# A change to a kernel

A Trainium2 kernel in raw Bass. Each change is traced through the code before it is run; then its result is given, and at the end why.

## The inputs

From the reference program:

~~~python
D_MODEL = 1024
BATCH = 1
SEQ = 512
DEPTH = 1
DEC_BATCH = 8
DEC_SEQ = 1
PAST_LEN = 4096
PAGE_SIZE = 128
GDN_HEADS = 4
GDN_DK = 128
GDN_DV = 128
CONV_W = 4
CHUNK = 64
MLA_HEADS = 4
Q_LORA = 384
KV_LORA = 256
QK_NOPE = 128
QK_ROPE = 64
V_HEAD = 128
ROPE_THETA = 10000.0
Q_BLOCK = 128
MEM_TOKENS = 256
MEM_HEADS = 4
MEM_HD = 128
D_FF = -(-8 * D_MODEL // (3 * 256)) * 256
EPS = 1e-6
GDN_QK = GDN_HEADS * GDN_DK
GDN_V = GDN_HEADS * GDN_DV
CONV_DIM = 2 * GDN_QK + GDN_V
MLA_QDIM = MLA_HEADS * (QK_NOPE + QK_ROPE)
MLA_KVDIM = MLA_HEADS * (QK_NOPE + V_HEAD)
MLA_SCALE = (QK_NOPE + QK_ROPE) ** -0.5
MEM_DIM = MEM_HEADS * MEM_HD
MIX_OUT = GDN_V + MLA_HEADS * V_HEAD
IN_SPLITS = (CONV_DIM, CONV_DIM + GDN_V, CONV_DIM + GDN_V + GDN_HEADS,
             CONV_DIM + GDN_V + 2 * GDN_HEADS, CONV_DIM + GDN_V + 2 * GDN_HEADS + Q_LORA)
IN_DIM = IN_SPLITS[-1] + KV_LORA + QK_ROPE
kernel_name = 'hybrid_gdn_mla_mem_decoder_step'
F32 = jnp.float32
~~~

The reference program's inputs, by name, type and shape:

~~~text
x_prompt: float32 [1, 512, 1024]
x_sample: float32 [8, 1, 1024]
cache_mla_ckv: float32 [1, 320, 128, 256]
cache_mla_kpe: float32 [1, 320, 128, 64]
cache_mem_k: float32 [1, 8, 256, 4, 128]
cache_mem_v: float32 [1, 8, 256, 4, 128]
state_gdn_S: float32 [1, 8, 4, 128, 128]
state_gdn_conv: float32 [1, 8, 3, 1536]
page_table: int32 [8, 32]
mem_prompt: float32 [1, 256, 1024]
norm_mix_g: float32 [1, 1024]
w_in: float32 [1, 1024, 2760]
gdn_conv_w: float32 [1, 4, 1536]
gdn_A_log: float32 [1, 4]
gdn_dt_bias: float32 [1, 4]
gdn_out_norm_g: float32 [1, 128]
mla_q_a_norm_g: float32 [1, 384]
mla_w_q_b: float32 [1, 384, 768]
mla_kv_a_norm_g: float32 [1, 256]
mla_w_kv_b: float32 [1, 256, 1024]
mla_qn_nope_g: float32 [1, 128]
mla_qn_rope_g: float32 [1, 64]
mla_kn_nope_g: float32 [1, 128]
mla_kn_rope_g: float32 [1, 64]
w_mix_out: float32 [1, 1024, 1024]
norm_mem_g: float32 [1, 1024]
mem_wq: float32 [1, 1024, 512]
mem_wk: float32 [1, 1024, 512]
mem_wv: float32 [1, 1024, 512]
mem_wo: float32 [1, 512, 1024]
mem_qn_g: float32 [1, 128]
mem_kn_g: float32 [1, 128]
norm_ffn_g: float32 [1, 1024]
ffn_w_gate: float32 [1, 1024, 2816]
ffn_w_up: float32 [1, 1024, 2816]
ffn_w_down: float32 [1, 2816, 1024]
~~~

## The kernel

This version passes the check below. Parts that the changes do not touch are left out, as marked.

~~~python
import concourse.bass as bass
from concourse import mybir
from contextlib import ExitStack
import numpy as np
F32 = mybir.dt.float32
F32R = mybir.dt.float32r
I32 = mybir.dt.int32
ALU = mybir.AluOpType
ACT = mybir.ActivationFunctionType
AX = mybir.AxisListType.X
RMAX = bass.bass_isa.ReduceOp.max
P = 128
DM = 1024
KD = DM // P
T = 512
# ... lines 16 to 21 stand in the diff
CH = 64
NCH = T // CH
CONV = 3 * H * HD
NCC = CONV // P
TAPS = 4
QL = 384
KL = 256
RO = 64
HALF = RO // 2
PAGES = 32
# ... lines 32 to 34 left out
FF = 2816
NF = FF // P
EPS = 1e-6
NEG = -1e30
MLA_SCALE = (HD + RO) ** -0.5
MEM_SCALE = HD ** -0.5
LEVELS = 6
TAIL = 2 * H + QL + KL + RO
C_ID, C_ONE, C_CAUS, C_TRI, C_STR, C_LVL = 0, 128, 256, 384, 448, 512
# ... lines 44 to 77 left out
    def __init__(self, eng, sem, at=0):
        self.eng, self.sem, self.n = eng, sem, at
# ... lines 80 to 90 left out
def build_in(nc, io, ctx):
    names = {}
    def sem(name):
        if name not in names:
            names[name] = nc.alloc_semaphore(name=name)
        return names[name]
# ... lines 97 to 102 left out
    bank = [ctx.enter_context(nc.psum_tensor(f"bank{i}", [P, 512], F32)) for i in range(8)]
    def b3(i, n, w, p=P, at=0):
        return bank[i][0:p, at:at + n * w].rearrange("p (n w) -> p n w", n=n)
    con = sb("con", [P, C_ALL])
    ident = con[:, C_ID:C_ID + P]
# ... lines 108 to 116 left out
    yT = sb("yT", [P, 2 * H, TA])
    table = sb("table", [1, NB * PAGES], I32)
    zS = sb("zS", [P, H, TA])
    small = sb("small", [P, 64])
    ARENA = 43300
    arena = sb("arena", [P, ARENA])
    arena_base = nc.sbuf_base - 4 * ARENA
    def rounded(name, off, n):
        assert off + n <= ARENA, name
        return nc.alloc_sbuf_tensor_at(name, [P, n], F32R, offset=arena_base + 4 * off)
# ... lines 127 to 143 left out
    A_HT = 0
    A_X = 4160
    A_XN = 9280
    A_RING = 11328
    A_TAILW = 15424
    A_QKV = 21120
    A_QKVS = 27300
    A_QA = 27396
    A_KV = 29316
# ... lines 153 to 158 stand in the diff
    A_CT = 5400
    A_K = 6440
    A_SQ = 9000
    A_ROT = 12840
    A_WKT = 15424
# ... lines 164 to 169 left out
    qps = keep[0:RO, 64:96].rearrange("p (b h) -> p b h", b=NB)
# ... lines 171 to 179 left out
    hT = at(A_HT, KD, TA)
# ... lines 181 to 183 left out
    y_t = io["y_prompt"].rearrange("o (t p) d -> (o t) p d", p=P)
    y_s = io["y_sample"].rearrange("b o d -> (b o) d")
    w_in = io["w_in"].rearrange("o (k p) n -> p (o k) n", p=P)
# ... lines 187 to 190 left out
    def norm_transpose(tag, xs, gain, dst, ready, extra_sync=None):
# ... lines 192 to 197 left out
        with nc.Block() as block:
            if extra_sync:
                @block.sync
                def _(sp):
                    extra_sync(sp)
            @block.scalar
            def _(act):
                st = Steps(act, sem(f"nt_act_{tag}"))
                for i, (x, rows, loaded) in enumerate(xs):
                    if loaded is not None:
                        act.wait_ge(loaded, 16)
                    st(nc.scalar.activation(squares[0:rows, :], x[0:rows, :], ACT.Square, accum_out=ssq[0:rows, i:i + 1]))
                    st(nc.scalar.activation(ssq[0:rows, i:i + 1], ssq[0:rows, i:i + 1], ACT.Ln, scale=1.0 / DM, bias=eps[0:rows, :]))
                    nc.scalar.activation(rstd[0:rows, i:i + 1], ssq[0:rows, i:i + 1], ACT.Exp, scale=-0.5).then_inc(s_rs, 1)
            @block.vector
            def _(dve):
# ... lines 214 to 216 left out
                def evacuate(i):
                    rows = xs[i][1]
                    for half in range(2):
                        dve.wait_ge(s_tr, 2 * i + half + 1)
                        nc.vector.tensor_tensor(dst[:, 4 * half:4 * half + 4, i * P:i * P + rows],
                                                b3(2 * (i % 2) + half, 4, P)[:, :, 0:rows],
                                                col(gain[:, 4 * half:4 * half + 4], P, 4, rows), ALU.mult).then_inc(s_ev, 1)
                for i, (x, rows, loaded) in enumerate(xs):
# ... lines 225 to 228 left out
                    if i >= 1:
                        evacuate(i - 1)
                evacuate(n - 1)
            @block.tensor
            def _(pe):
                if ready is not None:
                    pe.wait_ge(*ready)
                for i, (x, rows, loaded) in enumerate(xs):
                    pe.wait_ge(s_xn, i + 1)
                    for half in range(2):
                        if i >= 2:
                            pe.wait_ge(s_ev, 2 * (i - 2) + half + 1)
                        for k in range(4):
                            last = nc.tensor.transpose(b3(2 * (i % 2) + half, 4, P)[:, k, 0:rows],
                                                       xn[0:rows, i % 2, (4 * half + k) * P:(4 * half + k + 1) * P],
                                                       ident[0:rows, 0:rows])
                        last.then_inc(s_tr, 1)
    eps = sb("eps", [P, 1])
    sq_scratch = {}
    xt = at(A_X, NTA, DM)
# ... lines 249 to 256 stand in the diff
        @block.vector
        def _(dve):
            nc.vector.memset(eps[:], EPS).then_inc(eps_set, 1)
            nc.vector.memset(keep[:], 0.0).then_inc(eps_set, 1)
            nc.vector.memset(at(A_QKV, NCC, TAPS - 1 + T)[:, :, 0:TAPS - 1], 0.0).then_inc(eps_set, 1)
    def stage1_loads(sp):
        for t in range(NT):
            sp.dma_start(xt[:, t, :], x_t[t, :, :]).then_inc(x_in[t], 16)
            if t == 0:
# ... lines 266 to 274 stand in the diff
                             (g_qn, "mla_qn_nope_g", 1), (g_kn, "mla_kn_nope_g", 1), (g_mq, "mem_qn_g", 1),
                             (g_out, "gdn_out_norm_g", 1)):
            sp.dma_start(dst, gain_col(name, n), allow_slow_non_contiguous=True).then_inc(small_in, 16)
        for dst, name in ((r_kv, "mla_kv_a_norm_g"), (r_qr, "mla_qn_rope_g"), (r_kr, "mla_kn_rope_g"),
                          (r_mk, "mem_kn_g"), (r_qn, "mla_qn_nope_g"), (r_kn, "mla_kn_nope_g"), (r_mq, "mem_qn_g")):
            sp.dma_start(dst, gain_row(name)).then_inc(small_in, 16)
# ... lines 281 to 287 left out
    norm_transpose("mix", tiles, g_mix, hT, (con_in, 32), stage1_loads)
    qkv = at(A_QKV, NCC, TAPS - 1 + T)
    qkvs = at(A_QKVS, NCC, NB)
    zraw = at(A_Z, H, TA)
    tailw = at(A_TAILW, KD, TAIL)
    qa = at(A_QA, NTA, QL)
    kv = at(A_KV, NTA, KL + RO)
    ba = at(A_BA, NCH + 1, 2 * H)
# ... lines 296 to 364 stand in the diff
    kk = at(A_K, NTA, H * HD)
    qnT = at(A_QNT, H, TA)
    qpT = at(A_QPT, H, TA, p=RO)
    knT = at(A_KNT, H, T)
    vP = at(A_V, NT, H * HD)
    kpT = at(A_QA, T, p=RO)
# ... lines 371 to 379 left out
    WIDTH = [QL, KL, RO, HD, RO, HD]
    with nc.Block() as block:
        @block.scalar
        def _(act):
            st = Steps(act, sem("s3_act"))
            for n, (m, w) in enumerate(zip(NORMS, WIDTH)):
                act.wait_ge(s3_ss, n + 1)
                st(nc.scalar.activation(stats[:, 32:32 + m], stats[:, 0:m], ACT.Ln, scale=1.0 / w, bias=eps[:]))
                nc.scalar.activation(stats[:, 64:64 + m], stats[:, 32:32 + m], ACT.Exp, scale=-0.5).then_inc(s3_rs, 1)
        @block.vector
        def _(dve):
            st = Steps(dve, sem("s3_dve"))
            done = [0]
            def rms(v, m, w):
                s = scr[:, 0:m * w].rearrange("p (m w) -> p m w", m=m)
                st(nc.vector.tensor_tensor(s, v, v, ALU.mult))
                nc.vector.tensor_reduce(stats[:, 0:m], s, AX, ALU.add).then_inc(s3_ss, 1)
# ... lines 397 to 399 left out
            def rope(v, m, cos, sin):
                x1, x2 = v[:, :, :, 0:HALF], v[:, :, :, HALF:RO]
# ... lines 402 to 412 left out
            rms(qa, NTA, QL).then_inc(s3_qa, 1)
# ... lines 414 to 417 left out
            rope(kv[:, :, KL:KL + RO].unsqueeze(2), 1, angles(C_COS, 1), angles(C_SIN, 1)).then_inc(s3_c, 1)
            for k in range(3):
                dve.wait_ge(s3_t, k + 1)
                nc.vector.tensor_scalar(qaT[:, k, 0:T], bank[k][:], g_qa[:, k:k + 1], None, ALU.mult).then_inc(s3_e, 1)
            for k in range(2):
                dve.wait_ge(s3_t, 3 + k + 1)
                nc.vector.tensor_copy(cT[:, k, 0:T], bank[3 + k][:]).then_inc(s3_e, 1)
            dve.wait_ge(s3_t, 7)
            nc.vector.tensor_tensor(qaT[:, :, T:TA], b3(7, 3, NB), col(g_qa, P, 3, NB), ALU.mult)
            nc.vector.tensor_copy(cT[:, :, T:TA], b3(7, 2, NB, at=24)).then_inc(s3_e, 1)
# ... lines 428 to 430 left out
            for n, (kind, t, a) in enumerate(PRODUCTS):
# ... lines 432 to 434 left out
                if kind == "q":
                    dst = q[0:rows, t * H + 2 * a:t * H + 2 * a + 2, :].rearrange("p h w -> p (h w)")
# ... lines 437 to 469 left out
            nc.vector.tensor_copy(qpT[:, :, T:TA], b3(7, H, NB, p=RO, at=64)).then_inc(s3_e, 1)
            for h in range(H):
                dve.wait_ge(s3_t, 9 + 3 * h)
                nc.vector.tensor_scalar(qnT[:, h, 0:T], bank[3][:], g_qn, None, ALU.mult).then_inc(s3_e, 1)
                dve.wait_ge(s3_t, 10 + 3 * h)
                nc.vector.tensor_copy(qpT[:, h, 0:T], bank[4][0:RO, :]).then_inc(s3_e, 1)
                dve.wait_ge(s3_t, 11 + 3 * h)
                nc.vector.tensor_scalar(knT[:, h, :], bank[6][:], g_kn, None, ALU.mult).then_inc(s3_e, 1)
            for a in range(2):
                dve.wait_ge(s3_t, 9 + 3 * H + a)
                nc.vector.tensor_copy(wkT[:, 4 * a:4 * a + 4, :], b3(a, 4, P)).then_inc(s3_e, 1)
            dve.wait_ge(s3_e, 7 + 3 * H + 2)
            qg = scr[:, 1024:1056].rearrange("p (h b) -> p h b", h=H)
            nc.vector.tensor_scalar(qg, qnT[:, :, T:TA], g_kn, None, ALU.mult).then_inc(s3_q, 1)
# ... lines 484 to 488 left out
        def _(pe):
            pe.wait_ge(s3_qa, 1)
            def turn(dst, src, rows):
                return nc.tensor.transpose(dst, src, ident[0:rows, 0:rows])
# ... lines 493 to 559 left out
        def _(sp):
            sp.wait_ge(s3_c, 1)
            for o, (lo, w) in (("ckv", (0, KL)), ("kpe", (KL, RO))):
                sp.dma_start(io["p_" + o].rearrange("o b (t p) w -> p (o b t) w", p=P), kv[:, 0:NT, lo:lo + w]).then_inc(sem("out3"), 16)
                sp.dma_start(io["s_" + o].rearrange("o b s w -> (o b s) w"), kv[0:NB, NT, lo:lo + w]).then_inc(sem("out3"), 16)
            sp.wait_ge(sem("out3"), 64)
    def attention(tag, qT_of, kT_of, v_of, keys_of, scale, dst_of, rope_of=None, causal=False, base=0):
# ... lines 567 to 573 left out
        with nc.Block() as block:
# ... lines 575 to 608 left out
            def _(act):
                for n in range(n_items + 1):
# ... lines 611 to 618 left out
                    if m >= 0:
# ... lines 620 to 623 left out
                        nc.scalar.activation(probT[:, m % 2, 0:nk], bank[2 + m % 2][:, 0:nk], ACT.Copy).then_inc(a_pte, 1)
# ... lines 625 to 664 left out
    beta, gate, bexp, edec, etail = (gs(n) for n in range(5))
# ... lines 666 to 680 left out
    with nc.Block() as block:
        @block.sync
        def _(sp):
            sp.dma_start(cw48, io["gdn_conv_w"].rearrange("o w (c p) -> (o w c) p", p=P)).then_inc(f_in, 16)
            sp.dma_start(cprev, io["state_gdn_conv"].rearrange("o b w c -> (o b w) c")).then_inc(f_in, 16)
            sp.dma_start(io["s_conv"][0, :, 0:TAPS - 2, :], io["state_gdn_conv"][0, :, 1:TAPS - 1, :]).then_inc(f_out, 16)
            sp.wait_ge(f_ev, 8)
            sp.dma_start(io["p_conv"].rearrange("o b w c -> (o b w) c"), cvo).then_inc(f_out, 16)
            sp.dma_start(io["s_conv"][0, :, TAPS - 2, :], cso).then_inc(f_out, 16)
            sp.wait_ge(f_out, 48)
        @block.tensor
        def _(pe):
            pe.wait_ge(f_in, 32)
            nc.tensor.transpose(bank[0][:, 0:TAPS * NCC], cw48, ident[0:TAPS * NCC, 0:TAPS * NCC]).then_inc(f_pe, 1)
# ... lines 695 to 841 left out
    WQ = 2 * HD + 2 * H
# ... lines 843 to 877 left out
        sem(f"gdn_{x}") for x in ("chunk", "k_turned", "k_scaled", "v_turned", "v_scaled", "products", "masked", "levels", "first",
                                  "level_m", "level_d", "w", "w_taken", "v_new", "v_new_taken", "q_state", "q_state_scaled",
                                  "attn_v", "out_rstd", "out_squares", "out_normed", "k_v", "state", "out_turned", "out"))
# ... lines 881 to 888 left out
    PV_PER = 4
# ... lines 890 to 895 left out
    with nc.Block() as block:
        @block.sync
        def _(sp):
            sp.wait_ge(p_w, 1)
            sp.dma_start(qpair[0:RO, :, 0, :], qps).then_inc(sem("pair_in"), 16)
            sp.dma_start(qpair[RO:P, :, 1, :], qps).then_inc(sem("pair_in"), 16)
            sp.wait_ge(sem("pair_in"), 32)
        @block.vector
        def _(dve):
            st = Steps(dve, sem("prelude_dve"))
            nc.vector.memset(qpair, 0.0).then_inc(p_w, 1)
            for k in range(2):
                raw = w3[:, k, :, :]
# ... lines 909 to 926 left out
        def _(act):
            act.sem_inc(p_qa, 1)
            act.sem_inc(p_qb, 1)
        @block.tensor
        def _(pe):
            pe.sem_inc(p_kb, PAGE_CREDIT)
            pe.sem_inc(b_pv, 1)
            pe.sem_inc(g_qs, 1)
    with nc.Block() as block:
        @block.sync
        def _(sp):
            with sp.Fori(0, NB // 2) as i:
                for r in range(2):
                    sp.wait_ge(b_pv, 2 * i + (r + 1))
                    for g in range(PAGES // GROUP):
                        for n in range(g * GROUP, (g + 1) * GROUP):
                            phys = sp.value_load(table[0:1, bass.ds(i * (2 * PAGES) + (r * PAGES + n), 1)], min_val=0,
                                                 max_val=io["cache_mla_ckv"].shape[1] - 1)
                            sp.dma_start(cpage[r][:, n, :], io["cache_mla_ckv"][0, bass.ds(phys, 1), :, :].rearrange("a p c -> (a p) c")).then_inc(c_in[r][g], 16)
                            sp.dma_start(kpage[r][:, n, :], io["cache_mla_kpe"][0, bass.ds(phys, 1), :, :].rearrange("a p c -> (a p) c")).then_inc(c_in[r][g], 16)
        @block.tensor
        def _(pe):
# ... lines 949 to 958 left out
            def page_products(i, r, n):
# ... lines 960 to 965 left out
                cols = slice(0, 2 * HD + H) if r == 0 else slice(H, WQ)
# ... lines 967 to 975 left out
            def values(m, q, part):
                lo, hi = part * PV_PER, min((part + 1) * PV_PER, PAGES + 1)
# ... lines 978 to 1262 left out
    A_X2, A_H2 = 0, 5120
    x2 = at(A_X2, NTA, DM)
    hT2 = at(A_H2, KD, TA)
# ... lines 1266 to 1280 left out
    z6 = {n: sem(f"s6_{n}") for n in ("spread", "spread_done", "kv", "delta", "turned", "blocks", "outer", "updated", "o", "o2", "o_sq",
                                      "o_rs", "denominators", "latent", "mla", "out")}
    with nc.Block() as block:
        @block.sync
        def _(sp):
# ... lines 1286 to 1288 left out
            for t in range(NT):
                sp.dma_start(x2[:, t, :], x_t[t, :, :]).then_inc(x_back, 16)
            sp.dma_start(x2[0:NB, NT, :], x_s).then_inc(x_back, 16)
# ... lines 1292 to 1295 left out
        def _(pe):
# ... lines 1297 to 1307 left out
            last.then_inc(z6["kv"], 1)
            pe.wait_ge(z6["delta"], 1)
            nc.tensor.transpose(bank[3][0:SB, 0:P], dT6, ident)
            nc.tensor.transpose(bank[3][0:SB, P:2 * P], kq[:, 0, :], ident).then_inc(z6["turned"], 1)
# ... lines 1312 to 1323 left out
        def _(act):
            act.wait_ge(z6["o_sq"], 1)
            st = Steps(act, sem("s6_act"))
            st(nc.scalar.activation(s6, bank[2][:, 128:128 + SB], ACT.Ln, scale=1.0 / HD, bias=eps[:]))
            nc.scalar.activation(s6, s6, ACT.Exp, scale=-0.5).then_inc(z6["o_rs"], 1)
        @block.vector
        def _(dve):
# ... lines 1331 to 1354 left out
            dve.wait_ge(z6["kv"], 1)
# ... lines 1356 to 1361 left out
            for n in range(SB):
                dve.wait_ge(z6["outer"], n + 1)
                nc.vector.scalar_tensor_tensor(gst[:, n, :], gst[:, n, :], bcg[:, 1, n:n + 1], bank[4 + n % 4][:, 0:P],
                                               ALU.mult, ALU.add).then_inc(z6["updated"], 1)
# ... lines 1366 to 1371 left out
    def project(tag, lhs, w, nk, w_in_, extra_sync=None):
        done, taken = sem(f"{tag}_product"), sem(f"{tag}_added")
        pieces = [(t, a) for t in range(NTA) for a in range(2)]
        with nc.Block() as block:
            if extra_sync:
                @block.sync
                def _(sp):
                    extra_sync(sp)
# ... lines 1380 to 1391 left out
            def _(dve):
                dve.wait_ge(x_back, 16 * NTA)
                for n, (t, a) in enumerate(pieces):
                    rows = P if t < NT else NB
                    dve.wait_ge(done, n + 1)
                    nc.vector.tensor_tensor(x2[0:rows, t, a * 512:(a + 1) * 512], bank[n % 4][0:rows, :], x2[0:rows, t, a * 512:(a + 1) * 512],
                                            ALU.add).then_inc(taken, 1)
# ... lines 1399 to 1415 left out
    with nc.Block() as block:
        @block.sync
        def _(sp):
            sp.dma_start(wo, io["mem_wo"].rearrange("o (k p) n -> p (o k) n", p=P)).then_inc(wo_in, 16)
            sp.wait_ge(m_p, 4)
            sp.wait_ge(m_e, 8)
            sp.dma_start(io["p_mem_v"].rearrange("o b (t p) h w -> p (o b t) (h w)", p=P), mv).then_inc(m_out, 16)
            sp.wait_ge(m_k, 1)
            sp.dma_start(io["p_mem_k"].rearrange("o b (t p) h w -> p (o b t) (h w)", p=P), mk).then_inc(m_out, 16)
            sp.wait_ge(m_out, 32)
# ... lines 1426 to 1447 left out
        def _(act):
            st = Steps(act, sem("memory_act"))
            act.wait_ge(m_ss, 1)
            st(nc.scalar.activation(mstat[:, 8:16], mstat[:, 0:8], ACT.Ln, scale=1.0 / HD, bias=eps[:]))
            nc.scalar.activation(mstat[:, 16:24], mstat[:, 8:16], ACT.Exp, scale=-0.5).then_inc(m_rs, 1)
        @block.vector
        def _(dve):
            st = Steps(dve, sem("memory_dve"))
            for n in range(4):
                t, half = divmod(n, 2)
                dve.wait_ge(m_t, n + 1)
                nc.vector.tensor_copy(memT[:, 4 * half:4 * half + 4, t * P:(t + 1) * P], b3(n, 4, P)).then_inc(m_e, 1)
# ... lines 1460 to 1466 left out
            nc.vector.tensor_reduce(mstat[:, 0:8], s4, AX, ALU.add).then_inc(m_ss, 1)
# ... lines 1468 to 1482 left out
    with nc.Block() as block:
        @block.sync
        def _(sp):
            sp.wait_ge(q_p, NTA)
            sp.dma_start(ks8, io["cache_mem_k"].rearrange("o b (t p) h w -> p (o b t) (h w)", p=P)).then_inc(ks_in, 16)
            sp.dma_start(vs8, io["cache_mem_v"].rearrange("o b (t p) h w -> p (o b t) (h w)", p=P)).then_inc(vs_in, 16)
        @block.tensor
        def _(pe):
# ... lines 1491 to 1497 left out
            for h in range(H):
                if h >= 2:
                    pe.wait_ge(q_te, h - 1)
                for t in range(NTA):
                    rows = P if t < NT else NB
                    dst = bank[h % 2][:, t * P:(t + 1) * P] if t < NT else bank[2 + h % 2][:, 0:NB]
# ... lines 1504 to 1506 left out
        def _(act):
            st = Steps(act, sem("memq_act"))
            act.wait_ge(q_ss, 1)
            st(nc.scalar.activation(stats[:, 32:52], stats[:, 0:20], ACT.Ln, scale=1.0 / HD, bias=eps[:]))
            nc.scalar.activation(stats[:, 64:84], stats[:, 32:52], ACT.Exp, scale=-0.5).then_inc(q_rs, 1)
        @block.vector
        def _(dve):
# ... lines 1514 to 1522 left out
            nc.vector.tensor_reduce(stats[:, 0:20], s4, AX, ALU.add).then_inc(q_ss, 1)
            dve.wait_ge(q_rs, 1)
            nc.vector.tensor_tensor(m4, m4, col(stats[:, 64:84], P, 20, HD), ALU.mult).then_inc(q_n, 1)
            for h in range(H):
                dve.wait_ge(q_t, h + 1)
                nc.vector.tensor_scalar(mqT[:, h, 0:T], bank[h % 2][:], g_mq, None, ALU.mult)
                nc.vector.tensor_scalar(mqT[:, h, T:TA], bank[2 + h % 2][:, 0:NB], g_mq, None, ALU.mult).then_inc(q_te, 1)
# ... lines 1530 to 1538 left out
    with nc.Block() as block:
# ... lines 1540 to 1557 left out
        def _(act):
            act.wait_ge(v_sub, 1)
            nc.scalar.activation(sc8, sc8, ACT.Exp, scale=MEM_SCALE).then_inc(v_exp, 1)
        @block.gpsimd
        def _(pool):
            pool.wait_ge(v_mx, 1)
            nc.gpsimd.partition_all_reduce(rd8, mx8, P, RMAX).then_inc(v_all, 1)
        @block.vector
        def _(dve):
# ... lines 1567 to 1572 left out
            for b in range(NB):
# ... lines 1574 to 1580 left out
                st(nc.vector.tensor_reduce(sc8[:, b * NM:(b + 1) * NM, :].rearrange("p m h -> p (m h)"),
                                           prod.rearrange("p m (h w) -> p (m h) w", h=H), AX, ALU.add))
# ... lines 1583 to 1586 left out
            for m in range(NM):
                ins = nc.vector.tensor_tensor(s4[:, :, m, :], s4[:, :, m, :], rd3, ALU.subtract)
# ... lines 1589 to 1594 left out
            st(nc.vector.tensor_tensor(mx3, b4[:, :, 1, :], mx3, ALU.add))
            st(nc.vector.reciprocal(rd8, mx8))
            for m in range(NM):
                ins = nc.vector.tensor_tensor(s4[:, :, m, :], s4[:, :, m, :], rd3, ALU.mult)
                if m == 0:
                    st(ins)
# ... lines 1601 to 1707 stand in the diff
def kernel(**inputs):
    import numpy as _np
    import concourse.bacc as _bacc
    from concourse import mybir as _mybir
    from concourse.bass_utils import run_bass_kernel_spmd as _run
    nc = _bacc.Bacc("TRN2", target_bir_lowering=False, num_devices=1)
    arrays, io = {}, {}
    for name, value in list(inputs.items()) + [("constants", constant_table(PAGES * PG))]:
        a = _np.ascontiguousarray(value)
        arrays[f"in_{name}"] = a
        io[name] = nc.dram_tensor(f"in_{name}", a.shape, _mybir.dt.from_np(a.dtype), kind="ExternalInput").ap()
    for name, shape in OUTS.items():
        io[name] = nc.dram_tensor(f"out_{name}", shape, F32, kind="ExternalOutput").ap()
# ... lines 1721 to 1723 left out
~~~

## The check

Each version is built for the chip and then run in the instruction-level simulator with its race detector on. The run must end, and the outputs must be finite and agree with the reference within bounds. A version can fail by a data race, a semaphore race, a deadlock, NaN or inf, wrong values, a read of memory that it has not written, or a refusal by the build. The simulator fills memory that was never written with NaN and refuses most reads of bytes that still belong to an earlier tile.

## Change 1, to the kernel above

~~~diff
--- before.py
+++ after.py
@@ -16,6 +16,7 @@
 NT = T // P
 NB = 8
 TA = T + NB
+HALF_T = TA // 2
 NTA = NT + 1
 H = 4
 HD = 128
@@ -153,6 +154,7 @@
     A_BA = 30916
     A_Z = 30988
     A_WQB = 33068
+    A_RH = 35376
     A_WKV = 41200
     A_Q = 0
     A_QAT = 3840
@@ -249,8 +251,8 @@
     sq_scratch["mix"] = at(A_QA, DM)
     x_in = [sem(f"x_in{t}") for t in range(NTA)]
     con_in, tail_in = sem("con_in"), sem("tail_in")
-    ring = [at(A_RING + 2048 * s, KD, 256) for s in range(2)]
-    ring_in = [sem(f"ring_in{s}") for s in range(2)]
+    ring = [at(A_RING + 1024 * s, KD, P) for s in range(4)]
+    ring_in = [sem(f"ring_in{s}") for s in range(4)]
     small_in = sem("small_in")
     eps_set = sem("eps_set")
     with nc.Block() as block:
@@ -266,9 +268,9 @@
                 sp.dma_start(con[:], io["constants"]).then_inc(con_in, 16)
                 sp.dma_start(g_mix, gain_col("norm_mix_g", KD), allow_slow_non_contiguous=True).then_inc(con_in, 16)
         sp.dma_start(xt[0:NB, NT, :], x_s).then_inc(x_in[NT], 16)
-        for s in range(2):
-            sp.dma_start(ring[s], w_in[:, :, s * 256:(s + 1) * 256]).then_inc(ring_in[s], 16)
         sp.dma_start(at(A_TAILW, KD, TAIL), w_in[:, :, CONV + H * HD:CONV + H * HD + TAIL]).then_inc(tail_in, 16)
+        for s in range(4):
+            sp.dma_start(ring[s], w_in[:, :, s * P:(s + 1) * P]).then_inc(ring_in[s], 16)
         sp.dma_start(at(A_WQB, 3, 768), io["mla_w_q_b"].rearrange("o (k p) n -> p (o k) n", p=P)).then_inc(tail_in, 16)
         sp.dma_start(wkv, io["mla_w_kv_b"].rearrange("o (k p) n -> p (o k) n", p=P)).then_inc(tail_in, 16)
         for dst, name, n in ((g_mem, "norm_mem_g", KD), (g_ffn, "norm_ffn_g", KD), (g_qa, "mla_q_a_norm_g", 3),
@@ -296,69 +298,96 @@
     pj_done, pj_free = sem("proj_done"), sem("proj_free")
     tp_done, tp_free = sem("tail_done"), sem("tail_free")
     TAILS = [(t, a) for t in range(NTA) for a in range(2)]
+    h_low, h_high = rounded("h_low", A_HT, KD * TA), rounded("h_high", A_X, KD * TA)
+    ring_low = [rounded(f"ring_low{s}", A_RING + 1024 * s, KD * P) for s in range(4)]
+    ring_high = [rounded(f"ring_high{s}", A_RH + 1024 * s, KD * P) for s in range(4)]
+    h_split, w_split, w_high = sem("h_split"), sem("ring_split"), sem("ring_high")
+    h_high_ready = sem("h_high")
+    def part3(x):
+        return x[:].rearrange("p (k n) -> p k n", k=KD)
     with nc.Block() as block:
         @block.sync
         def _(sp):
             with sp.Fori(1, 4) as i:
-                for s in range(2):
-                    sp.wait_ge(pj_done, i * 4 + (2 * s - 2))
-                    sp.dma_start(ring[s], w_in[:, :, bass.ds(i * 512 + s * 256, 256)]).then_inc(ring_in[s], 16)
+                for s in range(4):
+                    sp.wait_ge(pj_done, i * 4 + (s - 3))
+                    sp.dma_start(ring[s], w_in[:, :, bass.ds(i * 512 + s * P, P)]).then_inc(ring_in[s], 16)
         @block.tensor
         def _(pe):
-            with pe.Fori(0, 4) as i:
-                for s in range(2):
-                    pe.wait_ge(ring_in[s], i * 16 + 16)
-                    for c in range(2):
-                        b = 2 * s + c
-                        pe.wait_ge(pj_free, i * 4 + (b + 1))
-                        for k in range(KD):
-                            w = ring[s][:, k, c * P:(c + 1) * P]
-                            nc.tensor.matmul(bank[b][:], w, hT[:, k, 0:T], start=(k == 0), stop=(k == KD - 1))
-                            last = nc.tensor.matmul(bank[4 + b][:, 0:NB], w, hT[:, k, T:TA], start=(k == 0), stop=(k == KD - 1))
-                        last.then_inc(pj_done, 1)
             pe.wait_ge(tail_in, 48)
-            pe.wait_ge(pj_free, 16 + 4)
             for n, (t, a) in enumerate(TAILS):
                 rows = P if t < NT else NB
-                lo, wd = ((2 * H, QL), (2 * H + QL, KL + RO))[a]
+                lo, wd = ((0, 2 * H + QL), (2 * H + QL, KL + RO))[a]
                 if n >= 4:
                     pe.wait_ge(tp_free, n - 3)
                 for k in range(KD):
                     last = nc.tensor.matmul(bank[n % 4][0:rows, 0:wd], hT[:, k, t * P:t * P + rows], tailw[:, k, lo:lo + wd],
                                             start=(k == 0), stop=(k == KD - 1))
                 last.then_inc(tp_done, 1)
-            for c in range(NCH + 1):
-                rows = CH if c < NCH else NB
-                for k in range(KD):
-                    last = nc.tensor.matmul(bank[4][0:rows, c * 8:c * 8 + 8], hT[:, k, c * CH:c * CH + rows], tailw[:, k, 0:2 * H],
-                                            start=(k == 0), stop=(k == KD - 1))
-            last.then_inc(tp_done, 1)
+            pe.wait_ge(tp_free, len(TAILS))
+            pe.wait_ge(h_split, 1)
+            with pe.Fori(0, 4) as i:
+                for s in range(4):
+                    pe.wait_ge(w_split, i * 4 + (s + 1))
+                    pe.wait_ge(pj_free, i * 4 + (s + 1))
+                    for k in range(KD):
+                        for m, (wp, hp) in enumerate(((ring_high, h_high), (ring_high, h_low), (ring_low, h_high))):
+                            for j in range(2):
+                                last = nc.tensor.matmul(bank[2 * s + j][:, 0:HALF_T], part3(wp[s])[:, k, :],
+                                                        part3(hp)[:, k, j * HALF_T:(j + 1) * HALF_T],
+                                                        start=(k == 0 and m == 0), stop=(k == KD - 1 and m == 2))
+                    last.then_inc(pj_done, 1)
         @block.scalar
         def _(act):
             act.sem_inc(pj_free, 4)
+            def split_high(i, s):
+                act.wait_ge(ring_in[s], i * 16 + 16)
+                nc.scalar.activation(ring_high[s][:], ring_low[s][:].bitcast(F32), ACT.Copy).then_inc(w_high, 1)
+            def evacuate(i, s, whole, samples):
+                act.wait_ge(pj_done, i * 4 + (s + 1))
+                nc.scalar.activation(whole[:, 0:HALF_T], bank[2 * s][:, 0:HALF_T], ACT.Copy)
+                nc.scalar.activation(whole[:, HALF_T:T], bank[2 * s + 1][:, 0:T - HALF_T], ACT.Copy)
+                nc.scalar.activation(samples, bank[2 * s + 1][:, T - HALF_T:HALF_T], ACT.Copy).then_inc(pj_free, 1)
+            nc.scalar.activation(h_high[:], h_low[:].bitcast(F32), ACT.Copy).then_inc(h_high_ready, 1)
+            for s in range(4):
+                split_high(0, s)
             with act.Fori(0, 3) as i:
-                for b in range(4):
-                    act.wait_ge(pj_done, i * 4 + (b + 1))
-                    nc.scalar.activation(qkv[:, bass.ds(i * 4 + b, 1), 3:3 + T].rearrange("p a t -> p (a t)"), bank[b][:], ACT.Copy)
-                    nc.scalar.activation(qkvs[:, bass.ds(i * 4 + b, 1), :].rearrange("p a t -> p (a t)"), bank[4 + b][:, 0:NB], ACT.Copy).then_inc(pj_free, 1)
-            for b in range(4):
-                act.wait_ge(pj_done, 12 + b + 1)
-                nc.scalar.activation(zraw[:, b, 0:T], bank[b][:], ACT.Copy)
-                nc.scalar.activation(zraw[:, b, T:TA], bank[4 + b][:, 0:NB], ACT.Copy).then_inc(pj_free, 1)
+                for s in range(4):
+                    evacuate(i, s, qkv[:, bass.ds(i * 4 + s, 1), 3:3 + T].rearrange("p a t -> p (a t)"),
+                             qkvs[:, bass.ds(i * 4 + s, 1), :].rearrange("p a t -> p (a t)"))
+                    if s:
+                        split_high(i + 1, s - 1)
+                split_high(i + 1, 3)
+            for s in range(4):
+                evacuate(3, s, zraw[:, s, 0:T], zraw[:, s, T:TA])
         @block.vector
         def _(dve):
             st = Steps(dve, sem("s2_dve"))
+            def split_low(i, s):
+                dve.wait_ge(w_high, i * 4 + (s + 1))
+                nc.vector.tensor_tensor(ring_low[s][:], ring_low[s][:].bitcast(F32), ring_high[s][:].bitcast(F32),
+                                        ALU.subtract).then_inc(w_split, 1)
             for tile in (qa[:, NT, :], kv[:, NT, :], ba[0:CH, NCH, :]):
                 st(nc.vector.memset(tile, 0.0))
             for n, (t, a) in enumerate(TAILS):
                 rows = P if t < NT else NB
                 dve.wait_ge(tp_done, n + 1)
-                dst = (qa, kv)[a]
-                wd = (QL, KL + RO)[a]
-                nc.vector.tensor_copy(dst[0:rows, t, :], bank[n % 4][0:rows, 0:wd]).then_inc(tp_free, 1)
-            dve.wait_ge(tp_done, len(TAILS) + 1)
-            nc.vector.tensor_copy(ba[0:CH, 0:NCH, :], b3(4, NCH, 8, p=CH))
-            nc.vector.tensor_copy(ba[0:NB, NCH, :], bank[4][0:NB, NCH * 8:NCH * 8 + 8])
+                if a:
+                    nc.vector.tensor_copy(kv[0:rows, t, :], bank[n % 4][0:rows, 0:KL + RO]).then_inc(tp_free, 1)
+                    continue
+                for c in range(2 if t < NT else 1):
+                    cr = CH if t < NT else NB
+                    nc.vector.tensor_copy(ba[0:cr, 2 * t + c, :], bank[n % 4][c * CH:c * CH + cr, 0:2 * H])
+                nc.vector.tensor_copy(qa[0:rows, t, :], bank[n % 4][0:rows, 2 * H:2 * H + QL]).then_inc(tp_free, 1)
+                if t == 0:
+                    for s in range(4):
+                        split_low(0, s)
+            dve.wait_ge(h_high_ready, 1)
+            dve.wait_ge(tp_done, len(TAILS))
+            nc.vector.tensor_tensor(h_low[:], h_low[:].bitcast(F32), h_high[:].bitcast(F32), ALU.subtract).then_inc(h_split, 1)
+            with dve.Fori(1, 4) as i:
+                for s in range(4):
+                    split_low(i, s)
     q = at(A_Q, NTA * H, HD + RO)
     qaT = at(A_QAT, 3, TA)
     cT = at(A_CT, 2, TA)
@@ -1601,107 +1630,257 @@
             ins.then_inc(v_p, 1)
             dve.wait_ge(v_o, 1)
             nc.vector.tensor_copy(yT[:, 0:H, T:TA], bank[3][:, 0:SB].rearrange("p (h b) -> p h b", h=H))
-    act_T = at(11400, NF, TA)
-    fring = [at(22840 + 1024 * s, KD, P) for s in range(4)]
+    A_ACT, A_HH, A_FR = 9280, 20720, 25920
+    act_T = at(A_ACT, NF, TA)
+    h2_low, h2_high = rounded("h2_low", A_H2, KD * TA), rounded("h2_high", A_HH, KD * TA)
+    gsil = [at(24880 + TA * c, TA) for c in range(2)]
+    fring = [at(A_FR + 2048 * s, KD, P) for s in range(4)]
+    fr_low = [rounded(f"ffn_low{s}", A_FR + 2048 * s, KD * P) for s in range(4)]
+    fr_high = [rounded(f"ffn_high{s}", A_FR + 2048 * s + 1024, KD * P) for s in range(4)]
     fr_in = [sem(f"ffn_in{s}") for s in range(4)]
-    gsil = at(9280, TA)
     wg, wu = (io[n].rearrange("o (k p) n -> p (o k) n", p=P) for n in ("ffn_w_gate", "ffn_w_up"))
     wd = io["ffn_w_down"].rearrange("o (k p) n -> p (o k) n", p=P)
+    NPART = 2
+    KQ = NF // NPART
+    down_at = [A_FR + 4 * 2048 + 2 * KQ * P * s for s in range(3)] + [A_H2]
+    down_raw = [at(a, KQ, P) for a in down_at]
+    down_low = [rounded(f"down_low{s}", a, KQ * P) for s, a in enumerate(down_at)]
+    down_high = [rounded(f"down_high{s}", a + KQ * P, KQ * P) for s, a in enumerate(down_at)]
+    d_in = [sem(f"down_in{s}") for s in range(4)]
     def ffn_first_loads(sp):
         for s in range(4):
             sp.dma_start(fring[s], (wg, wu)[s % 2][:, :, s // 2 * P:(s // 2 + 1) * P]).then_inc(fr_in[s], 16)
+        for s in range(3):
+            sp.dma_start(down_raw[s], wd[:, s % NPART * KQ:(s % NPART + 1) * KQ, s // NPART * P:(s // NPART + 1) * P]).then_inc(d_in[s], 16)
     project("memo", yT, wo, H, wo_in, ffn_first_loads)
     sq_scratch["ffn"] = at(11400, DM)
     norm_transpose("ffn", tiles2, g_ffn, hT2, None)
+    f_hh, f_hl = sem("ffn_rows_high"), sem("ffn_rows_split")
+    f_wh, f_w = sem("ffn_weights_high"), sem("ffn_weights_split")
     f_p, f_s, f_a = sem("ffn_products"), sem("ffn_silu"), sem("ffn_chunk")
-    SLOT = 3072
-    KQ = 6
-    down = [(a, k0, min(KQ, NF - k0)) for a in range(2) for k0 in range(0, NF, KQ)]
-    dslot = [26936 + SLOT * s for s in range(5)]
-    d_in = [sem(f"down_in{s}") for s in range(5)]
-    def down_view(n):
-        return at(dslot[n % 5], down[n][2], 512)
-    def load_down(sp, n):
-        a, k0, m = down[n]
-        sp.dma_start(down_view(n), wd[:, k0:k0 + m, a * 512:(a + 1) * 512]).then_inc(d_in[n % 5], 16)
+    PARTS = ((0, 0), (0, 1), (1, 0))
+    hp = [x[:].rearrange("p (k n) -> p k n", k=KD) for x in (h2_high, h2_low)]
+    fw = [[x[s][:].rearrange("p (k n) -> p k n", k=KD) for s in range(4)] for x in (fr_high, fr_low)]
+    HROWS = KD * TA // 2
     with nc.Block() as block:
         @block.sync
         def _(sp):
-            for n in range(5):
-                load_down(sp, n)
             with sp.Fori(1, NF // 2) as i:
                 for s in range(4):
                     sp.wait_ge(f_p, i * 2 + (s // 2 - 1))
                     sp.dma_start(fring[s], (wg, wu)[s % 2][:, :, bass.ds(i * (2 * P) + s // 2 * P, P)]).then_inc(fr_in[s], 16)
         @block.tensor
         def _(pe):
+            pe.wait_ge(f_hl, 2)
             with pe.Fori(0, NF // 2) as i:
                 for c in range(2):
                     pe.wait_ge(f_a, i * 2 + (c + 1))
                     for u in range(2):
-                        pe.wait_ge(fr_in[2 * c + u], i * 16 + 16)
+                        pe.wait_ge(f_w, i * 4 + (2 * c + u + 1))
                         for k in range(KD):
-                            w = fring[2 * c + u][:, k, :]
-                            nc.tensor.matmul(bank[2 * c + u][:], w, hT2[:, k, 0:T], start=(k == 0), stop=(k == KD - 1))
-                            last = nc.tensor.matmul(bank[4 + 2 * c + u][:, 0:NB], w, hT2[:, k, T:TA], start=(k == 0), stop=(k == KD - 1))
+                            for m, (wp, rp) in enumerate(PARTS):
+                                for j in range(2):
+                                    last = nc.tensor.matmul(bank[4 * c + 2 * u + j][:, 0:HALF_T], fw[wp][2 * c + u][:, k, :],
+                                                            hp[rp][:, k, j * HALF_T:(j + 1) * HALF_T],
+                                                            start=(k == 0 and m == 0), stop=(k == KD - 1 and m == 2))
                     last.then_inc(f_p, 1)
         @block.scalar
         def _(act):
-            with act.Fori(0, NF // 2) as i:
-                for c in range(2):
-                    act.wait_ge(f_p, i * 2 + (c + 1))
-                    act.wait_ge(f_a, i * 2 + (c + 2))
-                    nc.scalar.activation(gsil[:, 0:T], bank[2 * c][:], ACT.Silu)
-                    nc.scalar.activation(gsil[:, T:TA], bank[4 + 2 * c][:, 0:NB], ACT.Silu).then_inc(f_s, 1)
+            def split_high(i, s):
+                act.wait_ge(fr_in[s], i * 16 + 16)
+                nc.scalar.activation(fr_high[s][:], fr_low[s][:].bitcast(F32), ACT.Copy).then_inc(f_wh, 1)
+            def gate(i, c):
+                act.wait_ge(f_p, i * 2 + (c + 1))
+                act.wait_ge(f_a, i * 2 + (c + 1))
+                for j in range(2):
+                    last = nc.scalar.activation(gsil[c][:, j * HALF_T:(j + 1) * HALF_T], bank[4 * c + j][:, 0:HALF_T], ACT.Silu)
+                last.then_inc(f_s, 1)
+            raw = h2_low[:].bitcast(F32)
+            split_high(0, 0)
+            for j in range(2):
+                nc.scalar.activation(h2_high[:, j * HROWS:(j + 1) * HROWS], raw[:, j * HROWS:(j + 1) * HROWS], ACT.Copy).then_inc(f_hh, 1)
+            split_high(0, 1)
+            with act.Fori(0, NF // 2 - 1) as i:
+                split_high(i, 2)
+                split_high(i, 3)
+                gate(i, 0)
+                split_high(i + 1, 0)
+                split_high(i + 1, 1)
+                gate(i, 1)
+            split_high(NF // 2 - 1, 2)
+            split_high(NF // 2 - 1, 3)
+            for c in range(2):
+                gate(NF // 2 - 1, c)
         @block.vector
         def _(dve):
+            def split_low(i, s):
+                dve.wait_ge(f_wh, i * 4 + (s + 1))
+                nc.vector.tensor_tensor(fr_low[s][:], fr_low[s][:].bitcast(F32), fr_high[s][:].bitcast(F32),
+                                        ALU.subtract).then_inc(f_w, 1)
+            def chunk(i, c):
+                dve.wait_ge(f_s, i * 2 + (c + 1))
+                f = bass.ds(i * 2 + c, 1) if not isinstance(i, int) else slice(i * 2 + c, i * 2 + c + 1)
+                for j in range(2):
+                    last = nc.vector.tensor_tensor(act_T[:, f, j * HALF_T:(j + 1) * HALF_T].rearrange("p a t -> p (a t)"),
+                                                   bank[4 * c + 2 + j][:, 0:HALF_T], gsil[c][:, j * HALF_T:(j + 1) * HALF_T], ALU.mult)
+                last.then_inc(f_a, 1)
             dve.sem_inc(f_a, 2)
-            with dve.Fori(0, NF // 2) as i:
-                for c in range(2):
-                    dve.wait_ge(f_s, i * 2 + (c + 1))
-                    f = bass.ds(i * 2 + c, 1)
-                    nc.vector.tensor_tensor(act_T[:, f, 0:T].rearrange("p a t -> p (a t)"), bank[2 * c + 1][:], gsil[:, 0:T], ALU.mult)
-                    nc.vector.tensor_tensor(act_T[:, f, T:TA].rearrange("p a t -> p (a t)"), bank[4 + 2 * c + 1][:, 0:NB], gsil[:, T:TA],
-                                            ALU.mult).then_inc(f_a, 1)
-    e_p, e_u, e_y, e_out = sem("down_product"), sem("down_piece_used"), sem("y_ready"), sem("y_out")
+            raw = h2_low[:].bitcast(F32)
+            split_low(0, 0)
+            for j in range(2):
+                cols = slice(j * HROWS, (j + 1) * HROWS)
+                dve.wait_ge(f_hh, j + 1)
+                nc.vector.tensor_tensor(h2_low[:, cols], raw[:, cols], h2_high[:, cols].bitcast(F32), ALU.subtract).then_inc(f_hl, 1)
+            split_low(0, 1)
+            with dve.Fori(0, NF // 2 - 1) as i:
+                split_low(i, 2)
+                split_low(i, 3)
+                chunk(i, 0)
+                split_low(i + 1, 0)
+                split_low(i + 1, 1)
+                chunk(i, 1)
+            split_low(NF // 2 - 1, 2)
+            split_low(NF // 2 - 1, 3)
+            for c in range(2):
+                chunk(NF // 2 - 1, c)
+    A_AH = A_ACT + NF * TA
+    act_low, act_high = rounded("act_low", A_ACT, NF * TA), rounded("act_high", A_AH, NF * TA)
+    ap = [x[:].rearrange("p (k n) -> p k n", k=NF) for x in (act_high, act_low)]
+    dw = [[x[s][:].rearrange("p (k n) -> p k n", k=KQ) for s in range(4)] for x in (down_high, down_low)]
+    yf = [at(A_H2 + 2 * KQ * P + TA * c, TA) for c in range(2)]
+    e_ah, e_a = sem("inner_high"), sem("inner_split")
+    e_wh, e_w = sem("down_weights_high"), sem("down_weights_split")
+    e_p, e_y, e_t, e_x, e_out = sem("down_piece"), sem("down_evacuated"), sem("down_turned"), sem("y_ready"), sem("y_out")
+    GROUPS = (3, KQ - 3, NF - KQ)
+    y_all = io["y_prompt"].rearrange("o (t p) d -> p (o t) d", p=P)
     with nc.Block() as block:
         @block.sync
         def _(sp):
-            for n in range(5, len(down)):
-                sp.wait_ge(e_u, n - 4)
-                load_down(sp, n)
-            for n in range(2 * NTA):
-                a, t = divmod(n, NTA)
-                sp.wait_ge(e_y, n + 1)
-                cols = slice(a * 512, (a + 1) * 512)
-                if t < NT:
-                    sp.dma_start(y_t[t, :, cols], x2[:, t, cols]).then_inc(e_out, 16)
-                else:
-                    sp.dma_start(y_s[:, cols], x2[0:NB, t, cols]).then_inc(e_out, 16)
-            sp.wait_ge(e_out, 16 * 2 * NTA)
+            def load(i, n):
+                sp.wait_ge(e_p, i * 4 + (n + 1))
+                cols = bass.ds(i * (2 * P) + (2 + n // 2) * P, P)
+                sp.dma_start(down_raw[n], wd[:, n % 2 * KQ:(n % 2 + 1) * KQ, cols]).then_inc(d_in[n], 16)
+            def store(i, c):
+                cols = bass.ds(i * (2 * P) + c * P, P)
+                sp.wait_ge(e_x, i * 2 + (c + 3))
+                sp.dma_start(y_all[:, :, cols], x2[:, 0:NT, cols]).then_inc(e_out, 16)
+                sp.dma_start(y_s[:, cols], x2[0:NB, NT, cols]).then_inc(e_out, 16)
+            sp.dma_start(down_raw[3], wd[:, KQ:2 * KQ, P:2 * P]).then_inc(d_in[3], 16)
+            load(0, 0)
+            load(0, 1)
+            with sp.Fori(0, KD // 2 - 2) as i:
+                load(i, 2)
+                load(i, 3)
+                store(i, 0)
+                load(i + 1, 0)
+                load(i + 1, 1)
+                store(i, 1)
+            last = KD // 2 - 2
+            load(last, 2)
+            load(last, 3)
+            for i in (last, last + 1):
+                store(i, 0)
+                store(i, 1)
+            sp.wait_ge(e_out, 16 * 2 * KD)
         @block.tensor
         def _(pe):
-            for n, (a, k0, m) in enumerate(down):
-                pe.wait_ge(d_in[n % 5], 16 * (n // 5 + 1))
-                for t in range(NTA):
-                    rows = P if t < NT else NB
-                    if a == 1 and k0 == 0:
-                        pe.wait_ge(e_y, t + 1)
-                    for k in range(m):
-                        last = nc.tensor.matmul(bank[t][0:rows, :], act_T[:, k0 + k, t * P:t * P + rows], down_view(n)[:, k, :],
-                                                start=(k0 + k == 0), stop=(k0 + k == NF - 1))
-                    if k0 + m == NF:
-                        last.then_inc(e_p, 1)
-                    elif t == NTA - 1:
-                        last.then_inc(e_u, 1)
+            def products(i, c, first=False):
+                pe.wait_ge(e_y, i * 2 + (c + 1))
+                for n in (2 * c, 2 * c + 1):
+                    pe.wait_ge(e_w, i * 4 + (n + 1))
+                    for k in range(KQ):
+                        kk_ = (n % 2) * KQ + k
+                        if first and kk_ in (0, GROUPS[0], KQ):
+                            pe.wait_ge(e_a, (0, GROUPS[0], KQ).index(kk_) + 1)
+                        for m, (wp, rp) in enumerate(PARTS):
+                            for j in range(2):
+                                last = nc.tensor.matmul(bank[2 * c + j][:, 0:HALF_T], dw[wp][n][:, k, :],
+                                                        ap[rp][:, kk_, j * HALF_T:(j + 1) * HALF_T],
+                                                        start=(kk_ == 0 and m == 0), stop=(kk_ == NF - 1 and m == 2))
+                    last.then_inc(e_p, 1)
+            def turn(i, c):
+                pe.wait_ge(e_x, i * 2 + (c + 1))
+                pe.wait_ge(e_y, i * 2 + (c + 3))
+                for t in range(NT):
+                    nc.tensor.transpose(bank[4 + c][:, t * P:(t + 1) * P], yf[c][:, t * P:(t + 1) * P], ident)
+                nc.tensor.transpose(bank[6 + c][0:NB, 0:P], yf[c][:, T:TA], ident).then_inc(e_t, 1)
+            products(0, 0, first=True)
+            with pe.Fori(0, KD // 2 - 1) as i:
+                products(i, 1)
+                turn(i, 0)
+                products(i + 1, 0)
+                turn(i, 1)
+            last = KD // 2 - 1
+            products(last, 1)
+            turn(last, 0)
+            turn(last, 1)
+        @block.scalar
+        def _(act):
+            def split_high(i, n):
+                act.wait_ge(d_in[n], i * 16 + 16)
+                nc.scalar.activation(down_high[n][:], down_low[n][:].bitcast(F32), ACT.Copy).then_inc(e_wh, 1)
+            def evacuate(i, c):
+                act.wait_ge(e_p, i * 4 + (2 * c + 2))
+                act.wait_ge(e_t, i * 2 + (c + 1))
+                for j in range(2):
+                    last = nc.scalar.activation(yf[c][:, j * HALF_T:(j + 1) * HALF_T], bank[2 * c + j][:, 0:HALF_T], ACT.Copy)
+                last.then_inc(e_y, 1)
+            act.sem_inc(e_y, 2)
+            split_high(0, 0)
+            at_k = 0
+            for g, m in enumerate(GROUPS):
+                cols = slice(at_k * TA, (at_k + m) * TA)
+                nc.scalar.activation(act_high[:, cols], act_low[:, cols].bitcast(F32), ACT.Copy).then_inc(e_ah, 1)
+                at_k += m
+                if g == 1:
+                    split_high(0, 1)
+            split_high(0, 2)
+            split_high(0, 3)
+            with act.Fori(0, KD // 2 - 1) as i:
+                evacuate(i, 0)
+                split_high(i + 1, 0)
+                split_high(i + 1, 1)
+                evacuate(i, 1)
+                split_high(i + 1, 2)
+                split_high(i + 1, 3)
+            for c in range(2):
+                evacuate(KD // 2 - 1, c)
         @block.vector
         def _(dve):
-            for n in range(2 * NTA):
-                a, t = divmod(n, NTA)
-                rows = P if t < NT else NB
-                cols = slice(a * 512, (a + 1) * 512)
-                dve.wait_ge(e_p, n + 1)
-                nc.vector.tensor_tensor(x2[0:rows, t, cols], bank[t][0:rows, :], x2[0:rows, t, cols], ALU.add).then_inc(e_y, 1)
+            def split_low(i, n):
+                dve.wait_ge(e_wh, i * 4 + (n + 1))
+                nc.vector.tensor_tensor(down_low[n][:], down_low[n][:].bitcast(F32), down_high[n][:].bitcast(F32),
+                                        ALU.subtract).then_inc(e_w, 1)
+            def add(i, c):
+                cols = bass.ds(i * (2 * P) + c * P, P)
+                dve.wait_ge(e_t, i * 2 + (c + 3))
+                rows = x2[:, 0:NT, cols]
+                nc.vector.tensor_tensor(rows, b3(4 + c, NT, P), rows, ALU.add)
+                rows = x2[0:NB, NT, cols]
+                nc.vector.tensor_tensor(rows, bank[6 + c][0:NB, 0:P], rows, ALU.add).then_inc(e_x, 1)
+            dve.sem_inc(e_t, 2)
+            dve.sem_inc(e_x, 2)
+            split_low(0, 0)
+            at_k = 0
+            for g, m in enumerate(GROUPS):
+                cols = slice(at_k * TA, (at_k + m) * TA)
+                dve.wait_ge(e_ah, g + 1)
+                nc.vector.tensor_tensor(act_low[:, cols], act_low[:, cols].bitcast(F32), act_high[:, cols].bitcast(F32),
+                                        ALU.subtract).then_inc(e_a, 1)
+                at_k += m
+                if g == 1:
+                    split_low(0, 1)
+            split_low(0, 2)
+            split_low(0, 3)
+            with dve.Fori(0, KD // 2 - 1) as i:
+                split_low(i + 1, 0)
+                split_low(i + 1, 1)
+                add(i, 0)
+                split_low(i + 1, 2)
+                split_low(i + 1, 3)
+                add(i, 1)
+            for c in range(2):
+                add(KD // 2 - 1, c)
 OUTS = {"y_prompt": (1, T, DM), "y_sample": (NB, 1, DM), "p_ckv": (1, 1, T, KL), "p_kpe": (1, 1, T, RO),
         "p_mem_k": (1, 1, MEM, H, HD), "p_mem_v": (1, 1, MEM, H, HD), "p_S": (1, 1, H, HD, HD), "p_conv": (1, 1, TAPS - 1, CONV),
         "s_ckv": (1, NB, 1, KL), "s_kpe": (1, NB, 1, RO), "s_S": (1, NB, H, HD, HD), "s_conv": (1, NB, TAPS - 1, CONV)}
~~~

### Trace

1. The hunks in order.
 - `HALF_T = 260`; `A_RH = 35376`; ring becomes four 1024-word slots with four `ring_in`; loads are reordered.
 - Stage 2: TAILS run first and absorb the `ba` product. The projection becomes three F32R products over high and low parts in banks 0-7, with `w_high`, `w_split`, `h_high_ready`, `h_split`, `pj_done`, `pj_free`.
 - FFN: new `act_T`, `h2_high`, `gsil`, `fring` and `down_at` addresses; three down pieces load inside `project("memo")`.
 - Gate/up block: the same split, two `gsil`, semaphores `f_wh, f_w, f_hh, f_hl, f_p, f_s, f_a`.
 - Down block: transposed products in banks 0-3, turned through 4-7, with `e_*` semaphores and stores by column.

2. Stage 2 space. Ring: 11328 + 4096 = 15424, exactly A_TAILW. WQB ends at 33068 + 2304 = 35372, under 35376; `ring_high` ends at 39472, under 41200. `h_high` fills 4160..8320 over `xt`, whose readers ended with the earlier block. No overlap among the printed names.

3. Tails. `wd` is 392 or 320, within a bank. Columns 0:8 feed `ba`, 8:392 feed `qa`. For t=3, c=1 the destination is `ba[0:64, 7]`, from PSUM partitions 64..127; for t=4 it is index 8 with 8 rows. The starts 0 and 64 are quadrant boundaries. Memsets of the tail tiles go through `st` first. The bank is released by `tp_free` on the last reader of the in-order Vector queue. PE waits `tp_free` 10 before reusing banks 0-3.

4. Does the in-place `h_low` subtract destroy `hT` while tails still read it? DVE waits `tp_done` 10 and `h_high_ready` 1, so both the tail products and the ScalarE read are done. PE then waits `h_split`. Closed.

5. Ring trips. Trip 0: `split_high(0,s)` waits `ring_in` 16; DVE waits `w_high` s+1; PE waits `w_split` s+1 and `pj_free` s+1, with 4 credited. Trip 1 slot 0: SP waits `pj_done` 1, which follows every reader of the slot's two halves. ScalarE then waits `ring_in[0]` 32 and raises `w_high` 5. Its order is evacuate 0, evacuate 1, split 0, evacuate 2, split 1, evacuate 3, splits 2 and 3: the slot order stays 0..3. PE at (1,0) needs `pj_free` 5, given by evacuate (0,0). The last trip, i=3, is filled by `split_high(3,·)` at i=2 and evacuated into `zraw`. No cycle.

6. Columns. Half 1 starts at token 260, so 252 columns finish the prompt and 252..259 are the eight samples, as `evacuate` slices them. Each half has its own bank, so its `start` clears no other group. By the Trainium skill's page "PSUM — Partial Sum Buffer" the clear covers one bank × quadrants.

7. FFN addresses. x2 0..5120; h2 5120..9280; act 9280..20720; h2_high ..24880; gsil ..25920; fring ..34112; down slots 34112, 36928, 39744, ending 42560 under 43300. Slot 3 is 5120..7936 and `yf` 7936..8976, under 9280. `act_high` 20720..32160 stays below 34112 and covers only buffers whose use ended at the block end.

8. `ffn_first_loads` now writes within 25920..41152 during `project("memo")`, where the old one wrote 22840..26936. Does `wo` lie there? Its address stands in left-out lines, so no overlap is shown. During the norm that follows, squares sit at 11400..12424; the printed A_XN area is 9280..11328 if reused. Neither meets the loads. The `wo` question stays open.

9. Gate/up. ScalarE order: split 0, both h2 halves, split 1; then splits 2, 3, gate 0, splits 0', 1', gate 1. DVE mirrors it, so the `f_w` counts match slots. Trip 0: PE c=0 needs `f_w` 2, `f_hl` 2, `f_a` 1. Trip 1, c=0: `f_a` 3 means chunk (0,0) has finished with banks 0-3, and it followed gate (0,0) through `f_s` 1. SP reloads slots 0, 1 at `f_p` 1 and slots 2, 3 at 2. Loop i=9 prepares splits (10,0) and (10,1); the tail does (10,2), (10,3). `gsil[c]` is rewritten only after `f_a` 2i+c+1. Closed.

10. Down pieces. Slot n holds column block n//2 and half n%2. The preloads give (0,0), (0,1), (1,0); SP adds (1,1) over dead h2. `last.then_inc(e_p, 1)` is inside the n loop: four per pair. `load(0,0)` waits 1. `load(2,3)` waits 12 and takes column 896, ending at 1024. In the first product, kk 0, 3, 11 wait `e_a` 1, 2, 3, matching groups 3, 8, 11.

11. Is there a cycle through SP's `store`? `store(0,0)` needs `e_x` 3; `add(0,0)` needs `e_t` 3; `turn(0,0)` needs `e_y` 3 and products (0,1), all from data already loaded. Middle: `load(1,0)` needs `e_p` 5, from products (1,0), needing `e_y` 3 and `e_w` 5; piece (1,0) was requested before that store. Split (1,2) follows evacuate (0,1) at `e_p` 4, and its load needs only 3. Last: trip 3 uses `load(2,·)`. Sixteen stores give 256, the final wait. No cycle.

12. `e_t` is incremented by DVE (2) and by PE. Can they be confused? PE's first increment waits `e_y` 3, reached only after ScalarE saw `e_t` 1 from DVE; it also waits `e_x` 1, which DVE gives after `e_t`. They are ordered. `e_y` comes only from ScalarE, `e_x` only from DVE.

13. Reuse: `yf[c]` is rewritten after the earlier turn; banks 4+c and 6+c are rewritten after `e_x` 2i+c+1. Stores read columns whose add is complete, and later adds touch other columns.

14. Operands: all F32R matmul inputs are written under F32R names by ScalarE or VectorE; transposes use plain F32 `yf` with `ident`. The high×high, high×low and low×high products keep accuracy near fp32.

15. The riskiest new access is the early down load beside `wo`, closed by no printed line but contradicted by none. The riskiest printed one, the in-place `h_low`, is closed by `dve.wait_ge(tp_done, len(TAILS))`. The forecast is a pass.

Verdict before the run: it passes the check (chance of passing: 77 in 100).

### Result

The version read memory that it had not written, or went out of bounds.

~~~text
RuntimeError: Attempt to read data for sbuf tensor h_low_238 (id: 17) accessed memory that's potentially conflicting with
  - arena (line 103, 
~~~

## Why change 1 failed

Another version passed the same check. Against the failing version (the hunks that bear on the fault; 8 others are left out):

~~~diff
--- before.py
+++ after.py
@@ -342,13 +342,13 @@
             act.sem_inc(pj_free, 4)
             def split_high(i, s):
                 act.wait_ge(ring_in[s], i * 16 + 16)
-                nc.scalar.activation(ring_high[s][:], ring_low[s][:].bitcast(F32), ACT.Copy).then_inc(w_high, 1)
+                nc.scalar.activation(ring_high[s][:], ring[s].rearrange("p k n -> p (k n)"), ACT.Copy).then_inc(w_high, 1)
             def evacuate(i, s, whole, samples):
                 act.wait_ge(pj_done, i * 4 + (s + 1))
                 nc.scalar.activation(whole[:, 0:HALF_T], bank[2 * s][:, 0:HALF_T], ACT.Copy)
                 nc.scalar.activation(whole[:, HALF_T:T], bank[2 * s + 1][:, 0:T - HALF_T], ACT.Copy)
                 nc.scalar.activation(samples, bank[2 * s + 1][:, T - HALF_T:HALF_T], ACT.Copy).then_inc(pj_free, 1)
-            nc.scalar.activation(h_high[:], h_low[:].bitcast(F32), ACT.Copy).then_inc(h_high_ready, 1)
+            nc.scalar.activation(h_high[:], hT.rearrange("p k n -> p (k n)"), ACT.Copy).then_inc(h_high_ready, 1)
             for s in range(4):
                 split_high(0, s)
             with act.Fori(0, 3) as i:
@@ -365,7 +365,7 @@
             st = Steps(dve, sem("s2_dve"))
             def split_low(i, s):
                 dve.wait_ge(w_high, i * 4 + (s + 1))
-                nc.vector.tensor_tensor(ring_low[s][:], ring_low[s][:].bitcast(F32), ring_high[s][:].bitcast(F32),
+                nc.vector.tensor_tensor(ring_low[s][:], ring[s].rearrange("p k n -> p (k n)"), ring_high[s][:].bitcast(F32),
                                         ALU.subtract).then_inc(w_split, 1)
             for tile in (qa[:, NT, :], kv[:, NT, :], ba[0:CH, NCH, :]):
                 st(nc.vector.memset(tile, 0.0))
@@ -384,7 +384,7 @@
                         split_low(0, s)
             dve.wait_ge(h_high_ready, 1)
             dve.wait_ge(tp_done, len(TAILS))
-            nc.vector.tensor_tensor(h_low[:], h_low[:].bitcast(F32), h_high[:].bitcast(F32), ALU.subtract).then_inc(h_split, 1)
+            nc.vector.tensor_tensor(h_low[:], hT.rearrange("p k n -> p (k n)"), h_high[:].bitcast(F32), ALU.subtract).then_inc(h_split, 1)
             with dve.Fori(1, 4) as i:
                 for s in range(4):
                     split_low(i, s)
~~~

The failing read is `nc.scalar.activation(h_high[:], h_low[:].bitcast(F32), ACT.Copy)`. `h_low` comes from `alloc_sbuf_tensor_at` at `arena_base + 4 * A_HT`, over the bytes of `hT = at(A_HT, KD, TA)`. The mix `norm_transpose` wrote those bytes through `hT`, a view of `arena`. Nothing writes `h_low` before this read, so the bytes still belong to `arena`, which the message names.

The message omits the instruction, but the code fixes it. The Vector subtract that also reads `h_low` first waits `h_high_ready`, which this activation raises.

The rule comes from the message and the stated check: most reads under a second tensor name, this activation's among them, are refused while the bytes belong to the first, whatever the addresses. The repair reads through `hT.rearrange("p k n -> p (k n)")` and keeps `h_low` as the output of the subtract. It gives `ring_low[s]` the same treatment, where the DMA writes `ring[s]`.

The new operands name the same addresses, and the waits are unchanged in the printed hunks. The repair therefore satisfies ownership tracking and moves no data differently. By the code, a chip would read the right fp32 words either way, after the earlier block and the `ring_in` waits. Only the checker objects; no chip run is shown.

The trace in hindsight. Step 14 stopped short: "all F32R matmul inputs are written under F32R names by ScalarE or VectorE". That is true of the final operands, but it skips the splits that make them. Each split first reads the raw data through the low name, while the last write of those bytes was made under the arena's name.

Step 4 asked only whether the in-place subtract was ordered after the tail products, and closed on semaphores. It took `h_low` and `hT` as interchangeable because their bytes coincide. Step 5 did the same for the ring: `sp.dma_start(ring[s], ...)` writes the arena view, while `split_high` reads `ring_low[s]`. Steps 9 and 10 passed the same pattern in the FFN: `fr_low`, `h2_low`, `down_low` and `act_low` are read for the splits after writes through `fring`, `hT2`, `down_raw` and `act_T`. Step 15 then named the `h_low` subtract as the riskiest printed access and closed it with an ordering wait, which says nothing of ownership.

The printed `rounded`, which allocates a new tensor over the arena, together with the stated refusal of bytes that belong to an earlier tile, showed the fault before the run. The ordering and address counts hold on recount.

To carry over. When a change lays a second tensor over an arena for an in-place conversion, find for every read the last write of those bytes and compare the tensor names as well as the addresses and waits. `bitcast` on the new name does not make it the old tensor.
